# A change to a kernel

A Trainium2 kernel in raw Bass. Each change is traced through the code before it is run; then its result is given, and at the end why.

## The inputs

From the reference program:

~~~python
D_MODEL = 1024
BATCH = 1
SEQ = 512
DEPTH = 2
N_MIXERS = 2
N_A_LAYERS = (DEPTH + 1) // 2
N_B_LAYERS = DEPTH // 2
HG_EXPAND = 128
HG_HEADS = D_MODEL // HG_EXPAND
HG_KDIM = HG_EXPAND
HG_VDIM = D_MODEL // HG_HEADS
HG_CHUNK = 32
ATT_HEAD_DIM = 128
ATT_HEADS = D_MODEL // ATT_HEAD_DIM
DILATED_GROUPS = ((128, 1), (512, 4), (2048, 16))
N_GROUPS = len(DILATED_GROUPS)
ATT_QKV_COLS = N_GROUPS * 3 * ATT_HEADS * ATT_HEAD_DIM
ROPE_THETA = 500000.0
ROPE_DIM = ATT_HEAD_DIM // 4
D_FF = -(-(8 * D_MODEL) // (3 * 256)) * 256
NORM_EPS = 1e-6
ATT_HEADS_2 = 8
ATT_KV_HEADS = 2
ATT_HEAD_DIM_2 = 64
ATT_GROUP = ATT_HEADS_2 // ATT_KV_HEADS
WINDOW = 128
ATT_BLOCK = 128
ROPE_DIM_2 = ATT_HEAD_DIM_2 // 4
M_HEADS = 4
M_QK_DIM = 64
M_V_DIM = 128
M_CHUNK = 64
D_FF_2 = 4 * D_MODEL
EPS = 1e-6
ATT_Q_W = ATT_HEADS_2 * ATT_HEAD_DIM_2
ATT_KV_W = ATT_KV_HEADS * ATT_HEAD_DIM_2
M_QK_W = M_HEADS * M_QK_DIM
M_V_W = M_HEADS * M_V_DIM
D_IN = sum(IN_WIDTHS)
def setup_inputs(seed=0):
    out = dict(first_inputs(seed))
    for name, value in second_inputs(seed + 1).items():
        if name != "x":
            out[name + "_2"] = value
    return out
def setup_inputs(seed=0):
    import zlib
    import numpy as np
    out = dict(_drawn_inputs(seed))
    spreads = {}
    factors = {'norm_mix_2': 6.487,
     'att_q_norm_2': 8.0,
     'att_k_norm_2': 8.0,
     'att_sinks_2': 34.363,
     'm_head_norm_2': 8.0,
     'norm_ffn_2': 3.713}
    for name, (base, spread) in spreads.items():
        noise = np.random.default_rng([zlib.crc32(name.encode()), seed]).standard_normal(out[name].shape)
        drawn = base * np.exp(spread * noise) if base else spread * noise
        out[name] = jnp.asarray(drawn.astype(out[name].dtype))
    for name, factor in factors.items():
        out[name] = (out[name] * factor).astype(out[name].dtype)
    return out
~~~

## The kernel

This version passes the check below. Parts that the changes do not touch are left out, as marked.

~~~python
import concourse.bass as bass
import numpy as np
from concourse import mybir
from contextlib import ExitStack
F32 = mybir.dt.float32
F32R = mybir.dt.float32r
BF16 = mybir.dt.bfloat16
U16 = mybir.dt.uint16
I32 = mybir.dt.int32
ACT = mybir.ActivationFunctionType
ALU = mybir.AluOpType
AX = mybir.AxisListType.X
P = 128
S = 512
D = 1024
KT = D // P
TB = S // P
NEG = -1.0e30
EPS = 1e-6
HG_HEADS, HG_CHUNK = 8, 32
# ... lines 21 to 25 left out
SW_HEADS, SW_DIM = 8, 64
M_HEADS, M_CHUNK, M_DK = 4, 64, 64
FF2 = 4096
Z = {"q_a": 0, "k_a": 512, "v_a": 640, "q_m": 768, "k_m": 1024, "v_m": 1280, "o_m": 1792, "if": 2304, "gate": 2312}
ADA_BLOCKS = 12
ADA_FIRST = 4
SLOTS = 3
def constants():
# ... lines 34 to 39 left out
    mask32 = (s // HG_CHUNK == c // HG_CHUNK) & (s <= c)
# ... lines 41 to 50 left out
    first = {k: np.asarray(v, np.float32) for k, v in f.items()}
# ... lines 52 to 67 left out
    second = {k: np.asarray(v, np.float32) for k, v in g.items()}
# ... lines 69 to 96 left out
class Counts:
    def __init__(self, eng):
        self.eng, self.seen, self.given = eng, {}, {}
    def take(self, sem, n=1):
        self.seen[sem] = self.seen.get(sem, 0) + n
        self.eng.wait_ge(sem, self.seen[sem])
    def skip(self, sem, n):
        self.seen[sem] = self.seen.get(sem, 0) + n
    def at(self, sem):
        return self.seen.get(sem, 0)
    def give(self, ins, sem, n=1):
        ins.then_inc(sem, n)
        self.given[sem] = self.given.get(sem, 0) + n
    def made(self, sem, n):
        self.given[sem] = self.given.get(sem, 0) + n
    def own(self, sem):
        self.eng.wait_ge(sem, self.given[sem])
def gemm_plan():
    plan, order = {}, []
    def add(name, blocks, ktiles, evictor):
        chunks = -(-ktiles // 4)
        order.append(name)
        plan[name] = dict(blocks=blocks, chunks=chunks, ktiles=ktiles, evictor=evictor)
    def ffn1(l):
# ... lines 121 to 130 stand in the diff
    for p in range(4):
        add(f"at_qk{p}", 3, KT, "act")
    add("at_out", 2, KT, "dve")
    ffn1(1)
    for l in range(2):
# ... lines 136 to 146 left out
        g.update(c0=c, t0=t, inner0=inner, mine=freed[g["evictor"]], other=freed["dve" if g["evictor"] == "act" else "act"])
# ... lines 148 to 152 left out
def build(nc, a, out, where1, where2, where3, stop=None):
    plan, order, n_chunks = gemm_plan()
# ... lines 155 to 158 left out
    def sb(name, shape, dt=F32, stack=None):
        return (stack or ctx).enter_context(nc.sbuf_tensor(name, shape, dt))
    def sem(name):
        return ctx.enter_context(nc.semaphore(name))
    with ctx:
        hT = sb("hT", [P, KT, S])
        yT = sb("yT", [P, KT, S])
        u_hi, u_lo = sb("u_hi", [P, KT, S], F32R), sb("u_lo", [P, KT, S], F32R)
        w_hi = [sb(f"w_hi{i}", [P, 4, 512], F32R) for i in range(SLOTS)]
        with ExitStack() as room:
            raw = [sb(f"raw{i}", [P, 4, 512], F32, room) for i in range(SLOTS)]
        w_lo = [sb(f"w_lo{i}", [P, 4, 512], F32R) for i in range(SLOTS)]
        tmp = sb("tmp", [P, 8, S])
# ... lines 172 to 179 stand in the diff
            sel4, selk = sb("sel4", [P, 512], F32, room), sb("selk", [P, 2, P], F32, room)
        ada_raw = sb("ada_raw", [P, 2, 4, 512])
        ada_room = ExitStack()
        acc, mask32 = sb("acc", [P, 512], F32, ada_room), sb("mask32_sb", [P, P], F32, ada_room)
        with ExitStack() as room:
            hg_q, hg_f, hg_g = (sb(n, [P, 8, S], F32, room) for n in ("hg_q", "hg_f", "hg_g"))
            hg_v = sb("hg_v", [P, TB, D], F32, room)
            decay = sb("decay", [P, HG_HEADS, S // HG_CHUNK], F32, room)
# ... lines 188 to 210 left out
        hg_state = yT[:, 0:4, :].rearrange("p a (b c) -> p (a b) c", c=P)
# ... lines 212 to 220 left out
        G = ctx.enter_context(nc.psum_tensor("G", [P, 4, 512], F32))
        X = ctx.enter_context(nc.psum_tensor("X", [P, 4, 512], F32))
        s_raw = [sem(f"raw_landed{i}") for i in range(SLOTS)]
        s_hi, s_lo = sem("w_hi_ready"), sem("w_lo_ready")
        s_inner, s_tile = sem("inner_chunk_used"), sem("tile_summed")
        s_free = {"act": sem("act_freed_tile"), "dve": sem("dve_freed_tile")}
        s_in, s_con, s_con2 = sem("inputs_landed"), sem("masks_landed"), sem("rope_tables_landed")
        s_ada, s_ada_first = [sem("ada_landed0"), sem("ada_landed1")], sem("first_ada_landed1")
        s_astep, s_asum, s_mod = sem("ada_product_added"), sem("ada_summed"), sem("mod_ready")
        s_dve, s_act = sem("dve_order"), sem("act_order")
        s_sq, s_sqd, s_std = sem("square_ready"), sem("square_summed"), sem("std_ready")
        s_diag, s_spread = sem("rstd_on_diagonal"), sem("rstd_spread")
        s_yout, s_ysum, s_rstd = sem("half_y_copied"), sem("half_y_summed"), sem("rstd_ready")
        s_part, s_first, s_acc, s_mix = sem("half_tile_summed"), sem("first_square_ready"), sem("first_squares_added"), sem("mix_ready")
        s_h, s_n, s_uhi, s_u = sem("h_tile_ready"), sem("normed_tile_ready"), sem("u_hi_ready"), sem("u_ready")
        s_silu, s_ff, s_fhi, s_fr = sem("silu_ready"), sem("hidden_ready"), sem("hidden_hi_ready"), sem("hidden_split")
# ... lines 237 to 244 stand in the diff
        ws = {k: sem("window_" + k) for k in ("q_squares", "k_squares", "q_sums", "k_sums", "q_std", "k_std", "q_scaled", "q_rotated", "k_rotated", "k_spread", "k_ready",
                                              "scores", "maximum", "weights", "normalized", "transposed", "copied", "output", "done", "sinks")}
        s_gate = sem("gates_ready")
        at = {k: sem("attention_" + k) for k in ("rotated", "scores", "maximum", "weights", "transposed", "copied",
                                                 "output", "scaled", "output_transposed", "done")}
        s_rope1, s_res, s_out = sem("first_rope_done"), sem("result_ready"), sem("result_written")
# ... lines 251 to 260 left out
        LBC, HNG, MHN = 104, 112, 120
        NMIX, NFFN, QN, KN = 64, 80, 96, 98
        A1, C1, A2, C2 = 0, 8, 16, 24
        blk = lambda j: slice(j * P, (j + 1) * P)
# ... lines 265 to 287 left out
        def z_ended(T):
            if not 8 <= T - 1 < Z_TICKS:
                return None
            kind, b, s, m = z_tick(T - 1)
# ... lines 292 to 297 left out
            return 62 + 4 * h
        def heads_at(T, after):
            return [h for h in range(M_HEADS) if head_start(h) + after == T]
        def keys_of(i):
# ... lines 302 to 313 stand in the diff
        HEADS = set(TAILS.values())
        half = [slice(0, 256), slice(256, 512)]
        def half_tile(hf, m):
            return G[:, 2 * hf + m // 2, (m % 2) * 256:(m % 2) * 256 + 256]
# ... lines 318 to 344 left out
        def wait_used(eng, c):
            name, b, s = where_chunk[c]
            g = plan[name]
            if s < g["chunks"] - 1:
                eng.wait_ge(s_inner, g["inner0"] + b * (g["chunks"] - 1) + s + 1)
            else:
                eng.wait_ge(s_tile, g["t0"] + 4 * b + 4)
# ... lines 352 to 359 stand in the diff
                return one(a["attn_w_out"][0])
            if name == "at_v":
                return [(0, rows(a["attn_w_in"][0])[:, :, (b // 2) * 3 * D + 2 * D + (b % 2) * 512:][:, :, 0:512])]
            if name.startswith("at_qk"):
# ... lines 364 to 473 left out
        def _(act):
            n = Counts(act)
            sc = nc.scalar
            def split(name, b, s):
                g = plan[name]
                c = g["c0"] + b * g["chunks"] + s + 2
                if c >= n_chunks:
                    return
                slot = c % SLOTS
                act.wait_ge(s_raw[slot], landed(c))
                nk, w = extent(c)
                sc.copy(w_hi[slot][:, 0:nk, 0:w], raw[slot][:, 0:nk, 0:w]).then_inc(s_hi, 1)
            def linear(name, evict, after=None, bs=None):
                g = plan[name]
                for b in bs or blocks(name):
                    for s in range(g["chunks"] - 1):
                        split(name, b, s)
                    evict(g, b)
                    split(name, b, g["chunks"] - 1)
                    if after:
                        after(b)
            def evicted(g, b, m, *instructions):
                act.wait_ge(s_tile, b * 4 + (g["t0"] + m + 1))
                for f in instructions[:-1]:
                    f()
                instructions[-1]().then_inc(s_free["act"], 1)
# ... lines 500 to 517 left out
                    act.wait_ge(s_tile, g["t0"] + 4 + 2 * i + 2)
# ... lines 519 to 532 left out
                        act.wait_ge(s_tile, g["t0"] + m + 1)
# ... lines 534 to 670 left out
            def split_tiles(src, hi, s_done, ready=None):
                for k in range(KT):
                    if ready:
                        ready(k)
                    n.give(sc.copy(hi[:, k, :], src[:, k, :]), s_done)
# ... lines 676 to 678 left out
            for s in range(2):
                act.wait_ge(s_raw[s], 32)
                sc.copy(w_hi[s][:, :, :], raw[s][:, :, :]).then_inc(s_hi, 1)
            sc.sem_inc(s_free["act"], 4)
            def first_norm(l, q, ready, src):
                norm(ready, src)
                to_u(lambda k: mix[:, 32 * l + 16 * q + k:32 * l + 16 * q + k + 1],
# ... lines 686 to 712 stand in the diff
                    act.wait_ge(at["transposed"], t + 1)
                    nb, pt = w0 // P, att_pt[t % 2]
                    if i < TB - 1:
                        sc.copy(pt[:, 0:w0], X[:, 2, 0:w0])
                        ins = sc.copy(pt[0:32 * (i + 1), w0:w0 + 256], X[0:32 * (i + 1), 2, w0:w0 + 256])
# ... lines 718 to 720 left out
                for t in att_at(T, 1):
# ... lines 722 to 724 left out
                    sc.activation(att_p[t % 2][:, 0:w], X[:, t % 2, 0:w], ACT.Exp, bias=stat[:, c + 1:c + 2], scale=ATT_SCALE,
                                  accum_out=stat[:, c + 2:c + 3]).then_inc(at["weights"], 1)
                for t in att_at(T, 7):
                    if t % TB == TB - 1:
                        h = t // TB
                        act.wait_ge(at["output_transposed"], h + 1)
                        sc.copy(yT[:, h, :].rearrange("p (i a r) -> p i a r", i=TB, r=4), X[:, 3, :].rearrange("p (i r a) -> p i a r", i=TB, r=4)).then_inc(at["done"], 1)
# ... lines 732 to 748 left out
                    act.wait_ge(s_tile, plan["at_out"]["t0"])
# ... lines 750 to 771 left out
            def window(T, l):
# ... lines 773 to 776 left out
                for u in win_at(T, 1):
                    c = 12 * (u % 2)
                    n.take(ws["maximum"])
                    for a_ in range(2):
                        sc.activation(win_p[u % 2][:, 256 * a_:256 * a_ + 256], X[:, a_, 0:256], ACT.Exp,
                                      bias=stat[:, c + 2 + a_:c + 3 + a_], scale=SW_DIM ** -0.5, accum_out=stat[:, c + 4 + a_:c + 5 + a_])
# ... lines 783 to 829 left out
            def z_ticks(l):
                z_freed[0] = plan[f"z{l}"]["mine"] + 20
                for T in range(8, Z_TICKS):
# ... lines 833 to 838 left out
                        act.wait_ge(s_tile, plan[f"br{l}"]["t0"])
# ... lines 840 to 843 left out
                    if ended is not None and ended[0] != "br":
                        kind, b, m = ended
                        z_evict(l, kind, b, m)
                    kind, b, s, m = z_tick(T)
# ... lines 848 to 854 left out
            def z_evict(l, kind, b, m):
# ... lines 856 to 872 left out
                elif m < 2:
                    evicted(g, b, m, lambda: sc.copy(z_om[:, 2 + m, :], G[:, m, :]))
                else:
                    evicted(g, b, m, lambda: sc.activation(z_if[:, m - 2, :], G[0:4, m, :], ACT.Identity, bias=gbias[:, 2 * l + m - 2:2 * l + m - 1]))
# ... lines 877 to 897 stand in the diff
                    def gates(g, b):
                        for m in range(2):
                            act.wait_ge(s_tile, b * 4 + (g["t0"] + m + 1))
                            act.wait_ge(s_free["dve"], b * 4 + (g["mine"] - 1 + m))
                            sc.activation(fold(silu_g[:, m, :]), summed_tile(name, b, m), ACT.Silu).then_inc(s_silu, 1)
                        for m in range(2):
                            act.wait_ge(s_free["dve"], b * 4 + (g["mine"] + 3 + m))
                            sc.copy(hid_hi[:, b * 2 + m, :], hid_f[:, m, :]).then_inc(s_fhi, 1)
# ... lines 906 to 948 left out
        def _(dve):
            n = Counts(dve)
            v = nc.vector
            tt, ts, stt = v.tensor_tensor, v.tensor_scalar, v.scalar_tensor_tensor
            def link(ins):
                n.give(ins, s_dve)
                n.own(s_dve)
            def split(name, b, s):
                g = plan[name]
                c = g["c0"] + b * g["chunks"] + s + 2
                if c >= n_chunks:
                    return
                slot = c % SLOTS
                dve.wait_ge(s_hi, c + 1)
                nk, w = extent(c)
                tt(w_lo[slot][:, 0:nk, 0:w], raw[slot][:, 0:nk, 0:w], w_hi[slot][:, 0:nk, 0:w].bitcast(F32), ALU.subtract).then_inc(s_lo, 1)
            def linear(name, evict, after=None, bs=None):
                g = plan[name]
                for b in bs or blocks(name):
                    ada = ada_index(name, b)
                    for s in range(g["chunks"] - 1):
                        split(name, b, s)
                    if ada is not None:
                        ada_products(ada)
                    evict(g, b)
                    if ada is not None:
                        ada_add(ada)
                    split(name, b, g["chunks"] - 1)
                    if after is not None:
                        after(b)
            def evicted(g, b, m, f):
                dve.wait_ge(s_tile, b * 4 + (g["t0"] + m + 1))
# ... lines 981 to 988 stand in the diff
                        dve.wait_ge(s_ada_first, i * 16 + 16)
                    else:
                        dve.wait_ge(s_ada[1], i * 16 + (16 - 16 * ADA_FIRST))
                    for k in range(4):
                        c = cond[:, 4 * s + k:4 * s + k + 1]
                        if s == k == 0:
                            ins = ts(acc[:, :], ada_raw[:, 0, 0, :], c, None, ALU.mult)
                        else:
                            dve.wait_ge(s_astep, i * 8 + (4 * s + k))
                            ins = stt(acc[:, :], ada_raw[:, s, k, :], c, acc[:, :], ALU.mult, ALU.add)
                        ins.then_inc(s_astep, 1)
            def ada_add(i):
                dve.wait_ge(s_asum, i + 1)
                tt(mod[:, bass.ds(i * 4, 4)], X[:, 3, 0:4], cols_a[:, bass.ds(i * 4, 4)], ALU.add).then_inc(s_mod, 1)
# ... lines 1003 to 1017 left out
            def split_lo(src, hi, lo, s_done):
                for k in range(KT):
                    n.take(s_done)
                    n.give(tt(lo[:, k, :], src[:, k, :], hi[:, k, :].bitcast(F32), ALU.subtract), s_u)
            parts = [0]
            def boundary(name):
                g = plan[name]
                s0 = g["chunks"] - 2
                c0, summed = residual(name), name.startswith("ffn_out")
# ... lines 1027 to 1048 left out
                def reciprocal(hf):
                    n.take(s_std)
                    j = slice(2 * hf, 2 * hf + 2)
                    n.give(v.reciprocal(rstd[:, 1, j], rstd[:, 0, j]), s_rstd)
                def scaled(hf, i):
# ... lines 1054 to 1070 left out
                        dve.wait_ge(s_tile, g["t0"] + 4 + 2 * i + 2)
# ... lines 1072 to 1081 left out
                        dve.wait_ge(s_tile, g["t0"] + 4 + 2 * i + 2)
# ... lines 1083 to 1087 left out
                def normed(hf, k):
# ... lines 1089 to 1172 left out
            def mixing(l, q):
                m0, c0, g0 = 48 * l + 24 * q, 32 * l + 16 * q, 32 * l + 16 * q
                stt(mix[:, c0:c0 + 8], mod[:, m0 + 8:m0 + 16], 1.0, cols_b[:, g0:g0 + 8], ALU.add, ALU.mult)
                return stt(mix[:, c0 + 8:c0 + 16], mod[:, m0 + 16:m0 + 24], 1.0, cols_b[:, g0 + 8:g0 + 16], ALU.add, ALU.mult)
# ... lines 1177 to 1193 left out
            for s in range(2):
                dve.wait_ge(s_hi, s + 1)
                tt(w_lo[s][:, :, :], raw[s][:, :, :], w_hi[s][:, :, :].bitcast(F32), ALU.subtract).then_inc(s_lo, 1)
            ada_add(0)
            for i in range(1, ADA_FIRST):
                ada_products(i)
                if i == 1:
                    norm_tail()
                ada_add(i)
# ... lines 1203 to 1263 stand in the diff
                c_a = float(np.float32(6.28125))
                c_b = float((np.array([two_pi - c_a], np.float32).view(np.uint32) & np.uint32(0xFFFFF000)).view(np.float32)[0])
                c_c = float(np.float32(two_pi - c_a - c_b))
                magic = float(1.5 * 2 ** 23)
# ... lines 1268 to 1406 left out
            def k_end(h):
                pr = h // 2
                for j in range(TB):
                    ins = ts(tmp[:, 3, blk(j)], z_km[:, j, pr * P:(pr + 1) * P], mcol[:, 16 + 4 * j + h:17 + 4 * j + h], None, ALU.mult)
                n.give(ins, ms["k_end"])
# ... lines 1412 to 1458 left out
            def z_ticks(l):
                for T in range(8, Z_TICKS):
# ... lines 1461 to 1471 left out
                    kind, b, s, m = z_tick(T)
# ... lines 1473 to 1487 left out
            def copy_out(g, b):
                for m in range(4):
                    evicted(g, b, m, lambda: v.tensor_copy(yT[:, b * 4 + m, :], G[:, m, :]))
            def add_out(dst):
                def f(g, b):
                    for m in range(4):
# ... lines 1494 to 1506 stand in the diff
                        mixing(1, 0)
                        n.give(mixing(1, 1), s_mix)
                    elif name in ("at_out", "ffn_out11"):
                        v.sem_inc(s_mix, 1)
# ... lines 1511 to 1513 left out
                elif name.startswith("ffn_in"):
                    l, hf = int(name[-2]), int(name[-1])
                    fr, fhi, silu = n.at("fr"), n.at("fhi"), n.at("silu")
                    def product(g, b):
                        for m in range(2):
                            dve.wait_ge(s_silu, b * 2 + (silu + m + 1))
                            v.sem_inc(s_free["dve"], 1)
# ... lines 1521 to 1523 left out
                        for m in range(2):
                            dve.wait_ge(s_fhi, b * 2 + (fhi + m + 1))
                            dve.wait_ge(s_free["dve"], b * 4 + (g["mine"] + 3 + m))
                            tt(hid_lo[:, b * 2 + m, :], hid_f[:, m, :], hid_hi[:, b * 2 + m, :].bitcast(F32), ALU.subtract).then_inc(s_fr, 1)
# ... lines 1528 to 1580 left out
        def _(pe):
            n = Counts(pe)
            mm, tr = nc.tensor.matmul, nc.tensor.transpose
            def linear(name, x_hi, x_lo, tiles=None, x0=lambda b: 0, after=None, tick=None):
                g = plan[name]
                other = "dve" if g["evictor"] == "act" else "act"
                if name not in HEADS and name != "at_out":
                    pe.wait_ge(s_free[other], g["other"])
                for b in blocks(name):
                    if name in HEADS and b == 0:
                        head(name, x_hi, x_lo, tiles)
                    elif name in TAILS and b == 1:
                        tail(name, x_hi, x_lo)
                    else:
                        plain(name, b, x_hi, x_lo, tiles, x0, range(1 if name == "at_out" and b == 0 else 0, g["chunks"]), tick=tick)
                    ada = ada_index(name, b)
                    if ada is not None:
                        ada_sum(ada)
                    if after is not None:
                        after(b)
            OUT_TICKS = (100, 102, 104, 106)
            def plain(name, b, x_hi, x_lo, tiles, x0, chunks, ms=range(4), tick=None):
                g = plan[name]
                for s in chunks:
# ... lines 1605 to 1608 left out
                    for m in ms:
# ... lines 1610 to 1616 left out
                        for part in (spec if isinstance(spec, list) else [None]):
                            for k in range(nk):
# ... lines 1619 to 1622 left out
                                for iw, ix in PASSES:
                                    first = kk == 0 and (iw, ix) == (0, 0) and (part is None or part is spec[0])
# ... lines 1625 to 1717 left out
            def head(name, x_hi, x_lo, tiles):
                g = plan[name]
                other = "dve" if g["evictor"] == "act" else "act"
                kind = kind_before[name]
# ... lines 1722 to 1773 left out
            def ada_sum(i):
                pe.wait_ge(s_astep, i * 8 + 8)
                if not isinstance(i, int) or i > 0:
                    pe.wait_ge(s_mod, i)
                for q in range(4):
                    ins = mm(X[:, 3, q:q + 1], acc[:, blk(q)], ones[:, 0:1], start=True, stop=True, skip_group_check=True)
                ins.then_inc(s_asum, 1)
# ... lines 1781 to 1793 left out
            def transposes(out_bank, src, count, sem_, dst0=0):
                for j in range(count):
                    ins = tr(out_bank[:, blk(dst0 + j)], src(j), ident)
                if sem_ is not None:
                    n.give(ins, sem_)
                return ins
# ... lines 1800 to 1802 left out
            for k in range(KT):
                if k == 4:
                    n.take(s_h, 1)
                transposes((G if k < 4 else X)[:, k % 4, :], lambda j: x_view[:, j, blk(k)], TB, p2d)
            n.take(s_h, 7)
            ada_sum(0)
# ... lines 1809 to 1849 stand in the diff
                    pe.wait_ge(at["scaled"], t + 1)
                    if i == 0 and h:
                        pe.wait_ge(at["done"], h)
                    ins = tr(X[:, 3, blk(i)], att_o[t % 2], ident)
                    if i == TB - 1:
                        ins.then_inc(at["output_transposed"], 1)
                for t in att_at(T, 0):
# ... lines 1857 to 1861 left out
                    if t >= 2:
                        pe.wait_ge(at["scaled"], t - 1)
# ... lines 1864 to 2019 left out
            def u_ready():
                operand[name] = (s_u, n.at(s_u))
                n.skip(s_u, KT * (2 if name in HEADS else 1))
            n.skip(s_fr, 2)
            fr = [0]
            def token_tiles(b, m):
# ... lines 2026 to 2028 left out
            def z_tiles(b, m):
# ... lines 2030 to 2032 left out
                    return [(m, (0, 512), (0, 512))]
                if b == 3 and m < 2:
                    return [(2 * m + j, (0, 256), (256 * j, 256 * j + 256)) for j in range(2)]
                if b == 4 and m >= 2:
# ... lines 2037 to 2051 stand in the diff
                    if hf == 0:
                        u_ready()
                    linear(name, u_hi, u_lo)
                    operand[f"ffn_out{l}{hf}"] = (s_fr, n.at(s_fr))
                    n.skip(s_fr, FF1_TILES[hf])
# ... lines 2057 to 2098 left out
def make(nc, inputs, stop=None):
    first, second, m = constants()
# ... lines 2101 to 2104 left out
    arrays.update(in_con1=con1, in_con2=con2, in_masks=masks)
# ... lines 2106 to 2118 left out
~~~

## The check

Each version is built for the chip and then run in the instruction-level simulator with its race detector on. The run must end, and the outputs must be finite and agree with the reference within bounds. A version can fail by a data race, a semaphore race, a deadlock, NaN or inf, wrong values, a read of memory that it has not written, or a refusal by the build. The simulator fills memory that was never written with NaN and refuses most reads of bytes that still belong to an earlier tile.

## Change 1, to the kernel above

~~~diff
--- before.py
+++ after.py
@@ -121,10 +121,7 @@
         for half, n in enumerate(FF1_TILES):
             add(f"ffn_in{l}{half}", n // 2, KT, "dve")
             add(f"ffn_out{l}{half}", 2, n, "dve")
-    add("hg_q", 2, KT, "act")
-    add("hg_f", 2, KT, "act")
-    add("hg_v", 2, KT, "act")
-    add("hg_g", 2, KT, "act")
+    add("hg", 8, KT, "act")
     add("hg_out", 2, KT, "dve")
     ffn1(0)
     add("at_v", 6, KT, "act")
@@ -172,8 +169,9 @@
         con1 = sb("con1", [P, max(v[1] for v in where1.values())])
         cols_a, cols_b = sb("cols_a", [P, P]), sb("cols_b", [P, P])
         mod, mix, cond, lbc = sb("mod", [P, 96]), sb("mix", [P, 64]), sb("cond", [P, KT]), sb("lbc", [P, 3, KT])
-        sinks, gbias, stat = sb("sinks", [P, 16]), sb("gbias", [4, 4]), sb("stat", [P, 24])
-        rstd = sb("rstd", [P, 3, TB])
+        sinks, stat = sb("sinks", [P, 16]), sb("stat", [P, 24])
+        last_columns = sb("rstd_and_gate_bias", [P, 16])
+        rstd, gbias = last_columns[:, 0:3 * TB].rearrange("p (a j) -> p a j", a=3), last_columns[0:M_HEADS, 12:16]
         with ExitStack() as room:
             masks = sb("masks", [P, max(v[1] for v in where3.values())], U16, room)
             cosT, sinT = sb("cosT", [P, S], F32, room), sb("sinT", [P, S], F32, room)
@@ -237,8 +235,8 @@
         d2p, d2a = sem("dve_made_for_pe"), sem("dve_made_for_act")
         a2d, a2p = sem("act_made_for_dve"), sem("act_made_for_pe")
         p2d, p2a = sem("pe_made_for_dve"), sem("pe_made_for_act")
-        hs = {k: sem("hgrn_" + k) for k in ("scores", "masked", "k_end", "k_end_transposed", "k_end_copied", "updates",
-                                            "states", "output", "squares", "std", "normed", "transposed", "done")}
+        hs = {k: sem("hgrn_" + k) for k in ("logs", "sums", "decays", "ready", "scores", "masked", "k_end", "k_end_transposed", "k_end_copied", "updates",
+                                            "states", "output", "squares", "std", "normed", "transposed", "scaled", "done")}
         ms = {k: sem("mlstm_" + k) for k in ("softplus", "rows", "rows_exp", "columns", "columns_copied", "k_transposed", "k_copied", "exponents", "weights_exp",
                                              "q_alone", "k_end", "scores", "decay", "weights", "q_decayed", "updates", "states",
                                              "output", "squares", "variance", "std", "normed", "transposed", "done")}
@@ -302,12 +300,22 @@
             return (i - 1, i) if i else (0,)
         def m_bank(c):
             return (2, c // 2) if c % 2 else (c // 6, c // 2 % 3)
-        def decay_heads(name, b):
-            first = {"hg_f": -2, "hg_v": 2, "hg_g": 6}[name] + 2 * b
-            return range(first, first + 2) if 0 <= first < HG_HEADS else ()
+        HG, HG_TICKS = (("q", 0), ("f", 0), ("v", 0), ("f", 1), ("q", 1), ("v", 1), ("g", 0), ("g", 1)), 64
+        HG_LOGS, HG_SCANS, HG_EXPS, HG_READY = ((17, 18), (33, 35)), (19, 20, 36, 37), (20, 21, 37, 38), (21, 22, 41, 42)
+        HG_ADA = {ADA_FIRST: (1, 2, 4), ADA_FIRST + 1: (5, 6, 8), ADA_FIRST + 2: (9, 10, 12), ADA_FIRST + 3: (13, 14, 16),
+                  ADA_FIRST + 4: (17, 18, 20), ADA_FIRST + 5: (26, 27, 28), ADA_FIRST + 6: (31, 32, 33), ADA_FIRST + 7: (44, 45, 46)}
+        def hg_start(h):
+            return 24 + 5 * h if h < 4 else 31 + 4 * h
+        def hg_back(h):
+            return hg_start(h) + (7 if 4 <= h < 7 else 5)
+        def hg_at(T, after):
+            return [h for h in range(HG_HEADS) if hg_start(h) + after == T]
+        def hg_pair(ticks, T):
+            return range(2 * ticks.index(T), 2 * ticks.index(T) + 2) if T in ticks else ()
+        def hg_landed(kind, h):
+            return plan["hg"]["mine"] + 4 * HG.index((kind, h // 4)) + h % 4 + 1
         def ada_index(name, b):
-            first = {"hg_q": ADA_FIRST, "hg_f": ADA_FIRST + 2, "hg_v": ADA_FIRST + 4, "hg_g": ADA_FIRST + 6,
-                     "ffn_in00": ADA_FIRST + 7, "ffn_out00": ADA_FIRST + 13, "ffn_in01": ADA_FIRST + 15}
+            first = {"ffn_in00": ADA_FIRST + 7, "ffn_out00": ADA_FIRST + 13, "ffn_in01": ADA_FIRST + 15}
             return first[name] + b if name in first and (name, b) != ("ffn_in00", 0) else None
         TAILS = {"hg_out": "ffn_in00", "ffn_out01": "at_v", "at_out": "ffn_in10", "ffn_out11": "z0",
                  "mo0": "ff_in00", "ff_out01": "z1", "mo1": "ff_in10"}
@@ -352,8 +360,9 @@
         def source(name, s, b, k0, k1):
             rows = lambda w: w.rearrange("(t p) n -> p t n", p=P)[:, k0:k1, :]
             one = lambda w, n=512, off=0: [(0, rows(w)[:, :, bass.ds(b * 512 + off, n)])]
-            if name in ("hg_q", "hg_f", "hg_v", "hg_g"):
-                return one(a["hgrn_w_in"][0], off=D * ("hg_q", "hg_f", "hg_v", "hg_g").index(name))
+            if name == "hg":
+                kind, hf = HG[b]
+                return [(0, rows(a["hgrn_w_in"][0])[:, :, bass.ds(D * "qfvg".index(kind) + 512 * hf, 512)])]
             if name == "hg_out":
                 return one(a["hgrn_w_out"][0])
             if name == "at_out":
@@ -686,27 +695,61 @@
                      lambda k: mod[:, 48 * l + 24 * q + k:48 * l + 24 * q + k + 1])
             def h_ready(k):
                 n.take(s_h)
-            def hgrn_sigmoids(name, b):
-                for h in decay_heads(name, b):
-                    if h == 0:
-                        act.wait_ge(s_free["act"], plan["hg_f"]["mine"] + 8)
-                    else:
-                        n.take(d2a)
-                    sc.activation(tmp[:, 0, :], hg_f[:, h, :], ACT.Sigmoid)
-                    n.give(sc.activation(tmp[:, 1, :], hg_f[:, h, :], ACT.Sigmoid, scale=-1.0), a2d)
-            def hgrn():
-                for h in range(-1, HG_HEADS + 1):
-                    if h + 1 < HG_HEADS:
-                        n.take(hs["k_end_transposed"])
-                        n.give(sc.copy(tmp[:, 1, :], G[:, 1, :]), hs["k_end_copied"])
-                    if 0 <= h < HG_HEADS:
-                        n.take(hs["output"])
-                        for j in range(TB):
-                            ins = sc.activation(tmp[:, 4, blk(j)], G[:, 2, blk(j)], ACT.Square, accum_out=stat[:, j:j + 1])
-                        n.give(ins, hs["squares"])
-                        n.own(hs["squares"])
-                        n.give(sc.activation(rstd[:, 0, :], stat[:, 0:TB], ACT.Sqrt, bias=EPS, scale=1.0 / P), hs["std"])
-                n.take(hs["done"], HG_HEADS)
+            def hgrn(T):
+                Dc, Di = (lambda h: hg_g[:, h % 4, :]), (lambda h: hg_g[:, 4 + h % 4, :])
+                for hf in range(2):
+                    four = slice(4 * hf, 4 * hf + 4)
+                    if T == HG_LOGS[hf][0]:
+                        if hf:
+                            n.take(hs["ready"], 4)
+                        act.wait_ge(s_free["act"], hg_landed("f", 4 * hf + 3))
+                        n.give(sc.activation(yT[:, 4:8, :], hg_f[:, four, :], ACT.Sigmoid, scale=-1.0), s_act)
+                        n.own(s_act)
+                        n.give(sc.activation(hg_f[:, four, :], hg_f[:, four, :], ACT.Sigmoid), s_act)
+                    elif T == HG_LOGS[hf][1]:
+                        n.own(s_act)
+                        for h in range(4 * hf, 4 * hf + 4):
+                            n.give(sc.activation(hg_f[:, h, :], hg_f[:, h, :], ACT.Ln, scale=lbc[:, 1, h:h + 1], bias=lbc[:, 0, h:h + 1]), hs["logs"])
+                for h in hg_pair(HG_EXPS, T):
+                    n.take(hs["sums"])
+                    sc.activation(Dc(h), hg_f[:, h, :], ACT.Exp)
+                    n.give(sc.activation(Di(h), hg_f[:, h, :], ACT.Exp, scale=-1.0), hs["decays"])
+                for h in [h for h in range(HG_HEADS) if hg_back(h) == T]:
+                    n.take(hs["transposed"])
+                    n.give(sc.activation(hg_q[:, h, :], X[:, 1, :], ACT.Identity, scale=cols_a[:, HNG + h:HNG + h + 1]), hs["scaled"])
+                for h in hg_at(T, 0):
+                    n.take(hs["k_end_transposed"])
+                    n.give(sc.copy(tmp[:, 1, :], X[:, 3, :]), hs["k_end_copied"])
+                for h in hg_at(T, 3):
+                    n.take(hs["output"])
+                    for j in range(TB):
+                        ins = sc.activation(tmp[:, 4, blk(j)], X[:, 0, blk(j)], ACT.Square, accum_out=stat[:, j:j + 1])
+                    n.give(ins, hs["squares"])
+                    n.own(hs["squares"])
+                    n.give(sc.activation(rstd[:, 0, :], stat[:, 0:TB], ACT.Sqrt, bias=EPS, scale=1.0 / P), hs["std"])
+            def hg_evict(b, m):
+                kind, hf = HG[b]
+                if kind == "q":
+                    evicted(plan["hg"], b, m, lambda: sc.activation(hg_q[:, 4 * hf + m, :], G[:, m, :], ACT.Silu))
+                elif kind == "f":
+                    evicted(plan["hg"], b, m, lambda: sc.copy(hg_f[:, 4 * hf + m, :], G[:, m, :]))
+                elif kind == "v":
+                    evicted(plan["hg"], b, m, lambda: sc.copy(hg_v[:, m, 512 * hf:512 * hf + 512], G[:, m, :]))
+                else:
+                    if (hf, m) == (0, 0):
+                        n.take(hs["ready"], 4)
+                    evicted(plan["hg"], b, m, lambda: sc.activation(hg_g[:, 4 * hf + m, :], G[:, m, :], ACT.Silu))
+            def hg_ticks():
+                for T in range(HG_TICKS + 1):
+                    hgrn(T)
+                    if T and (T - 1) % 8 // 4 == 1:
+                        hg_evict((T - 1) // 8, (T - 1) % 4)
+                    if T < HG_TICKS and T % 4 == 2:
+                        split("hg", T // 8, T % 8 // 4)
+                act.wait_ge(s_tile, plan["hg_out"]["t0"])
+                for k in range(KT):
+                    n.take(hs["done"])
+                    n.give(sc.copy(u_hi[:, k, :], hg_g[:, k, :]), s_uhi)
             def attention(T):
                 for t in att_at(T, 2):
                     i, w0 = t % TB, att_width(t % TB)[0]
@@ -877,21 +920,8 @@
             first_norm(0, 0, h_ready, hT)
             for name in order:
                 l = int(name[-2]) if name.startswith(("ffn", "ff_")) else 0
-                if name == "hg_q":
-                    linear(name, lambda g, b: [evicted(g, b, m, lambda: sc.activation(hg_q[:, b * 4 + m, :], G[:, m, :], ACT.Silu)) for m in range(4)])
-                elif name == "hg_f":
-                    linear(name, lambda g, b: [evicted(g, b, m, lambda: sc.copy(hg_f[:, b * 4 + m, :], G[:, m, :])) for m in range(4)],
-                           after=lambda b: hgrn_sigmoids("hg_f", b))
-                elif name == "hg_v":
-                    linear(name, lambda g, b: [evicted(g, b, m, lambda: sc.copy(hg_v[:, m, bass.ds(b * 512, 512)], G[:, m, :])) for m in range(4)],
-                           after=lambda b: hgrn_sigmoids("hg_v", b))
-                elif name == "hg_g":
-                    linear(name, lambda g, b: [evicted(g, b, m, lambda: sc.activation(hg_g[:, b * 4 + m, :], G[:, m, :], ACT.Silu)) for m in range(4)],
-                           after=lambda b: hgrn_sigmoids("hg_g", b))
-                    n.made(s_free["act"], plan["hg_g"]["mine"] + 8)
-                    n.own(s_free["act"])
-                    hgrn()
-                    split_tiles(hg_g, u_hi, s_uhi)
+                if name == "hg":
+                    hg_ticks()
                 elif name in TAILS:
                     norm_tail(name)
                 elif name.startswith("ffn_in"):
@@ -981,8 +1011,8 @@
                 f().then_inc(s_free["dve"], 1)
             def nothing(g, b):
                 pass
-            def ada_products(i):
-                for s in range(2):
+            def ada_products(i, parts=range(2)):
+                for s in parts:
                     if s == 0:
                         dve.wait_ge(s_ada[0], i * 16 + 16)
                     elif isinstance(i, int) and i < ADA_FIRST:
@@ -1203,61 +1233,79 @@
             dve.wait_ge(s_mod, ADA_FIRST)
             link(stt(mix[:, 0:8], mod[:, 8:16], 1.0, cols_b[:, 0:8], ALU.add, ALU.mult))
             to_u(hT)
-            def hgrn_decays(name, b):
-                F, K, F1, Dc, Di = (tmp[:, i, :] for i in (2, 1, 3, 4, 5))
-                for h in decay_heads(name, b):
-                    if h == 0:
-                        link(v.memset(F1, 0.0))
-                    n.take(a2d)
-                    ts(F, tmp[:, 0, :], lbc[:, 1, h:h + 1], lbc[:, 0, h:h + 1], ALU.mult, ALU.add)
-                    link(ts(K, K, lbc[:, 1, h:h + 1], None, ALU.mult))
-                    link(v.tensor_copy(F1[:, ::HG_CHUNK], F[:, ::HG_CHUNK]))
-                    link(v.memset(F[:, ::HG_CHUNK], 0.0))
-                    link(v.tensor_tensor_scan(Dc, F, F1, 0.0, ALU.mult, ALU.add))
-                    v.reciprocal(Di, Dc)
-                    v.tensor_copy(decay[:, h, :], Dc[:, HG_CHUNK - 1::HG_CHUNK])
-                    link(tt(hg_q[:, h, :], hg_q[:, h, :], Dc, ALU.mult))
-                    link(tt(hg_f[:, h, :], K, Di, ALU.mult))
-                    if h < HG_HEADS - 1:
-                        v.sem_inc(d2a, 1)
-                        n.made(d2a, 1)
-            def hgrn():
-                dve.wait_ge(s_free["act"], plan["hg_g"]["mine"] + 8)
+            def hgrn(T):
                 chunks = lambda t: t.rearrange("p (n c) -> p n c", c=HG_CHUNK)
                 by4 = lambda t: t.rearrange("p (j c) -> p j c", j=TB)
-                def k_end(h):
+                if T == HG_LOGS[0][0]:
+                    link(v.memset(tmp[:, 6, :], 1.0))
+                    link(v.memset(tmp[:, 6, ::HG_CHUNK], 0.0))
+                for h in hg_pair(HG_SCANS, T):
+                    n.take(hs["logs"])
+                    n.give(v.tensor_tensor_scan(hg_f[:, h, :], tmp[:, 6, :], hg_f[:, h, :], 0.0, ALU.mult, ALU.add), hs["sums"])
+                for h in hg_pair(HG_READY, T):
+                    Dc, Di = hg_g[:, h % 4, :], hg_g[:, 4 + h % 4, :]
+                    n.take(hs["decays"])
+                    dve.wait_ge(s_free["act"], hg_landed("q", h))
+                    v.tensor_copy(decay[:, h, :], Dc[:, HG_CHUNK - 1::HG_CHUNK])
+                    tt(hg_q[:, h, :], hg_q[:, h, :], Dc, ALU.mult)
+                    n.give(stt(hg_f[:, h, :], yT[:, 4 + h % 4, :], lbc[:, 1, h:h + 1], Di, ALU.mult, ALU.mult), hs["ready"])
+                for h in hg_at(T, 0):
+                    n.take(hs["scores"])
+                    n.give(tt(by4(tmp[:, 2 + h % 2, :]), by4(X[:, 2, :]), mask32[:, :].unsqueeze(1).broadcast_to([P, TB, P]), ALU.mult), hs["masked"])
+                for h in hg_at(T, 1):
+                    n.take(hs["updates"])
+                    link(v.tensor_copy(hg_state[:, 1, :], X[:, 0, 0:P]))
+                    for c in range(1, 15):
+                        ins = stt(hg_state[:, c + 1, :], hg_state[:, c, :], decay[:, h, c:c + 1], X[:, c % 4, blk(c // 4)], ALU.mult, ALU.add)
+                        if c < 14:
+                            link(ins)
+                    n.give(ins, hs["states"])
+                for i, (first, second, summed) in HG_ADA.items():
+                    if T in (first, second):
+                        ada_products(i, (0,) if T == first else (1,))
+                for h in hg_at(T, 4):
+                    n.take(hs["std"])
+                    link(v.reciprocal(rstd[:, 1, :], rstd[:, 0, :]))
+                    if h:
+                        n.take(hs["transposed"])
+                    n.give(tt(by4(tmp[:, 5, :]), by4(X[:, 0, :]), rstd[:, 1, :].unsqueeze(2).broadcast_to([P, TB, P]), ALU.mult), hs["normed"])
+                for h in hg_at(T, -1):
                     if h:
                         n.take(hs["k_end_transposed"])
-                    n.give(tt(chunks(tmp[:, 0, :]), chunks(hg_f[:, h, :]),
-                              decay[:, h, :].unsqueeze(2).broadcast_to([P, 16, HG_CHUNK]), ALU.mult), hs["k_end"])
-                k_end(0)
-                for h in range(-1, HG_HEADS + 1):
-                    if 0 <= h < HG_HEADS:
-                        n.take(hs["updates"])
-                        link(v.tensor_copy(hg_state[:, 1, :], X[:, 0, 0:P]))
-                        for c in range(1, 15):
-                            ins = stt(hg_state[:, c + 1, :], hg_state[:, c, :], decay[:, h, c:c + 1],
-                                      X[:, c % 4, blk(c // 4)], ALU.mult, ALU.add)
-                            if c < 14:
-                                link(ins)
-                        n.give(ins, hs["states"])
-                    if h + 1 < HG_HEADS:
-                        n.take(hs["scores"])
-                        n.give(tt(by4(tmp[:, 2 + (h + 1) % 2, :]), by4(G[:, 0, :]),
-                                  mask32[:, :].unsqueeze(1).broadcast_to([P, TB, P]), ALU.mult), hs["masked"])
-                    if h + 2 < HG_HEADS:
-                        k_end(h + 2)
-                    if h >= 1:
-                        n.take(hs["transposed"])
-                        n.give(stt(hg_g[:, h - 1, :], G[:, 3, :], cols_a[:, HNG + h - 1:HNG + h], hg_g[:, h - 1, :],
-                                   ALU.mult, ALU.mult), hs["done"])
-                    if 0 <= h < HG_HEADS:
-                        n.take(hs["std"])
-                        link(v.reciprocal(rstd[:, 1, :], rstd[:, 0, :]))
-                        n.give(tt(by4(tmp[:, 5, :]), by4(G[:, 2, :]), rstd[:, 1, :].unsqueeze(2).broadcast_to([P, TB, P]), ALU.mult),
-                               hs["normed"])
+                    n.own(hs["ready"])
+                    n.give(tt(chunks(tmp[:, 0, :]), chunks(hg_f[:, h, :]), decay[:, h, :].unsqueeze(2).broadcast_to([P, 16, HG_CHUNK]), ALU.mult),
+                           hs["k_end"])
+                for i, (first, second, summed) in HG_ADA.items():
+                    if T == summed:
+                        ada_add(i)
+            def hg_gated(h):
+                n.take(hs["scaled"])
+                dve.wait_ge(s_free["act"], hg_landed("g", h))
+                n.give(tt(hg_g[:, h, :], hg_q[:, h, :], hg_g[:, h, :], ALU.mult), hs["done"])
+            def hg_lower(k):
+                n.take(s_uhi)
+                n.give(tt(u_lo[:, k, :], hg_g[:, k, :], u_hi[:, k, :].bitcast(F32), ALU.subtract), s_u)
+            def hg_ticks():
+                for T in range(HG_TICKS):
+                    hgrn(T)
+                    if T == 47:
+                        dve.wait_ge(s_mod, ADA_BLOCKS)
+                        mixing(0, 0)
+                        n.give(mixing(0, 1), s_mix)
+                    elif T == 57:
+                        for h in range(4):
+                            hg_gated(h)
+                    if T % 4 == 3:
+                        split("hg", T // 8, T % 8 // 4)
+                for h in range(4, 7):
+                    hg_gated(h)
                 n.own(hs["done"])
-                split_lo(hg_g, u_hi, u_lo, s_uhi)
+                for k in range(4):
+                    hg_lower(k)
+                hg_gated(7)
+                n.own(hs["done"])
+                for k in range(4, KT):
+                    hg_lower(k)
             def rope_tables():
                 n.take(s_con, 64)
                 two_pi = 2 * np.pi
@@ -1494,13 +1542,8 @@
                         evicted(g, b, m, lambda: tt(dst[:, b * 4 + m, :], dst[:, b * 4 + m, :], G[:, m, :], ALU.add))
                 return f
             for name in order:
-                if name in ("hg_q", "hg_f", "hg_v", "hg_g"):
-                    linear(name, nothing, after=None if name == "hg_q" else lambda b: hgrn_decays(name, b))
-                    if name == "hg_g":
-                        dve.wait_ge(s_mod, ADA_BLOCKS)
-                        mixing(0, 0)
-                        n.give(mixing(0, 1), s_mix)
-                        hgrn()
+                if name == "hg":
+                    hg_ticks()
                 elif name in TAILS:
                     if name == "ffn_out01":
                         dve.wait_ge(s_mod, 24)
@@ -1809,41 +1852,45 @@
             norm()
             for i in range(1, ADA_FIRST):
                 ada_sum(i)
-            def hgrn():
-                pe.wait_ge(s_free["act"], plan["hg_g"]["mine"] + 8)
-                for h in range(-1, HG_HEADS + 1):
-                    if 0 <= h < HG_HEADS:
-                        n.take(hs["k_end_copied"])
-                        for c in range(15):
-                            r = slice(32 * (c % 4), 32 * (c % 4) + 32)
-                            ins = mm(X[:, c % 4, blk(c // 4)], tmp[r, 1, blk(c // 4)], hg_v[r, c // 4, blk(h)],
-                                     start=True, stop=True, skip_group_check=True)
-                        n.give(ins, hs["updates"])
-                    if h >= 1:
-                        n.take(hs["normed"])
-                        if h >= 2:
-                            n.take(hs["done"])
-                        transposes(G[:, 3, :], lambda j: tmp[:, 5, blk(j)], TB, hs["transposed"])
-                    if h + 1 < HG_HEADS:
-                        if h >= 0:
-                            n.take(hs["masked"])
-                        for j in range(TB):
-                            ins = mm(G[:, 0, blk(j)], hg_f[:, h + 1, blk(j)], hg_q[:, h + 1, blk(j)], start=True, stop=True, skip_group_check=True)
-                        n.give(ins, hs["scores"])
-                        n.take(hs["k_end"])
-                        transposes(G[:, 1, :], lambda j: tmp[:, 0, blk(j)], TB, hs["k_end_transposed"])
-                    if 0 <= h < HG_HEADS:
-                        n.take(hs["states"])
-                        if h == HG_HEADS - 1:
-                            n.take(hs["masked"])
-                        for j in range(TB):
-                            mm(G[:, 2, blk(j)], tmp[:, 2 + h % 2, blk(j)], hg_v[:, j, blk(h)], start=j == 0, stop=False, skip_group_check=True)
-                        for c in range(1, 16):
-                            r = slice(32 * (c % 4), 32 * (c % 4) + 32)
-                            ins = mm(G[r, 2, blk(c // 4)], hg_q[:, h, 32 * c:32 * c + 32], hg_state[:, c, :],
-                                     start=False, stop=c == 15, skip_group_check=True, tile_position=(0, 32 * (c % 4)))
-                        n.give(ins, hs["output"])
-                n.take(hs["done"])
+            def hgrn(T):
+                for h in hg_at(T, 0):
+                    n.take(hs["ready"])
+                    for j in range(TB):
+                        ins = mm(X[:, 2, blk(j)], hg_f[:, h, blk(j)], hg_q[:, h, blk(j)], start=True, stop=True, skip_group_check=True)
+                    n.give(ins, hs["scores"])
+                    n.take(hs["k_end"])
+                    pe.wait_ge(s_mod, max(i for i, t in HG_ADA.items() if t[2] < T) + 1)
+                    transposes(X[:, 3, :], lambda j: tmp[:, 0, blk(j)], TB, hs["k_end_transposed"])
+                for h in hg_at(T, 1):
+                    n.take(hs["k_end_copied"])
+                    n.take(hs["masked"])
+                    back = sum(hg_back(e) < T for e in range(HG_HEADS))
+                    if back:
+                        pe.wait_ge(hs["scaled"], back)
+                    if h % 4 == 0:
+                        pe.wait_ge(s_free["act"], hg_landed("v", h + 3))
+                    for c in range(15):
+                        r = slice(32 * (c % 4), 32 * (c % 4) + 32)
+                        ins = mm(X[:, c % 4, blk(c // 4)], tmp[r, 1, blk(c // 4)], hg_v[r, c // 4, blk(h)],
+                                 start=True, stop=True, skip_group_check=True)
+                    n.give(ins, hs["updates"])
+                for h in hg_at(T, 3):
+                    n.take(hs["states"])
+                    for j in range(TB):
+                        mm(X[:, 0, blk(j)], tmp[:, 2 + h % 2, blk(j)], hg_v[:, j, blk(h)], start=j == 0, stop=False, skip_group_check=True)
+                    for c in range(1, 16):
+                        r = slice(32 * (c % 4), 32 * (c % 4) + 32)
+                        ins = mm(X[r, 0, blk(c // 4)], hg_q[:, h, 32 * c:32 * c + 32], hg_state[:, c, :],
+                                 start=False, stop=c == 15, skip_group_check=True, tile_position=(0, 32 * (c % 4)))
+                    n.give(ins, hs["output"])
+                for h in [h for h in range(HG_HEADS) if hg_back(h) == T]:
+                    n.take(hs["normed"])
+                    transposes(X[:, 1, :], lambda j: tmp[:, 5, blk(j)], TB, hs["transposed"])
+                for i, (first, second, summed) in HG_ADA.items():
+                    if T == summed:
+                        ada_sum(i)
+            def hg_tiles(b, m):
+                return [(m, (0, 512), (0, 512))] if HG[b][0] == "v" else None
             def attention(T):
                 for t in att_at(T, 6):
                     h, i = divmod(t, TB)
@@ -2037,15 +2084,13 @@
                     return (256 + 4 * (m - 2), 260 + 4 * (m - 2))
                 return None
             for name in order:
-                if name in ("hg_q", "hg_f", "hg_v", "hg_g"):
-                    if name == "hg_q":
-                        u_ready()
-                    linear(name, u_hi, u_lo, token_tiles if name == "hg_v" else None)
-                    if name == "hg_g":
-                        hgrn()
-                elif name in ("hg_out", "at_out"):
-                    if name == "hg_out":
-                        u_ready()
+                if name == "hg":
+                    u_ready()
+                    linear(name, u_hi, u_lo, hg_tiles, tick=hgrn)
+                elif name == "hg_out":
+                    u_ready()
+                    linear(name, u_hi, u_lo, tick=lambda t: hgrn(HG_TICKS + t))
+                elif name == "at_out":
                     linear(name, u_hi, u_lo)
                 elif name.startswith("ffn_in"):
                     l, hf = int(name[-2]), int(name[-1])
~~~

### Trace

1. Hunks in order.
   - `gemm_plan`: four projections become `hg`, 8 blocks of 2 chunks.
   - `gbias` moves into columns 12:16 of the `rstd` tensor.
   - `hs` gains `logs`, `sums`, `decays`, `ready`, `scaled`.
   - Tick tables and helpers replace `decay_heads`; `ada_index` loses the hg names.
   - `source` reads the block order from `HG`.
   - ACT: `hgrn(T)`, `hg_evict`, `hg_ticks`, using hg_q, hg_f, hg_g, yT 4:8, tmp 1 and 4, and X banks 0, 1, 3.
   - ACT dispatch now calls `hg_ticks`.
   - `ada_products` takes `parts`.
   - DVE: `hgrn(T)`, `hg_gated`, `hg_lower`, `hg_ticks`, using tmp 0, 2, 3, 5, 6 and X banks 0 to 3; its dispatch follows.
   - PE: `hgrn(T)` in X instead of G, interleaved as a tick of `linear`; its dispatch follows.

2. `rstd`/`gbias`: columns 0:12 as [P,3,4], and `last_columns[0:M_HEADS, 12:16]` is [4,4]. They are disjoint, and the shapes match `gbias[:, 2 * l + m - 2:...]`. Space shrinks slightly.

3. Evictions. `if T and (T - 1) % 8 // 4 == 1` gives block b at T=8b+5..8b+8. So q0 is 5..8, f0 13..16, v0 21..24, f1 29..32, q1 37..40, v1 45..48, g0 53..56, g1 61..64. Sigmoids at 17 and 33 follow f0 and f1, each behind `hg_landed("f", 4 * hf + 3)`.

4. Can the second sigmoid overwrite yT 4:8 while heads 0..3 still read it? `ready` for heads 0..3 is given at DVE T=21 and 22, and ACT does `n.take(hs["ready"], 4)` at 33. That closes the read. The Exp of heads 4, 5 into hg_g 0 and 4 comes at 37, behind the same wait. g0 overwrites hg_g at 53 after `if (hf, m) == (0, 0): n.take(hs["ready"], 4)`, a total of 8. The state view uses yT 0:4, so it is disjoint from 4:8.

5. Arithmetic: Ln(lbc1·sigmoid + lbc0), then the scan `mask*state + log` with tmp 6 zero at every 32nd column, restarting each chunk. Exp gives the product and Exp of the negative its inverse. K is sigmoid(-f) times lbc1 times the inverse, as before. Values agree in form.

6. Head times: `hg_start` gives 24, 29, 34, 39, 47, 51, 55, 59. `hg_back` gives 29, 34, 39, 44, 54, 58, 62, 64. Head 0: k_end at 23, `ready` from 21, scores at 24, updates at 25 with v0 landed at 24, states at 25, output at 27, normed at 28, transposed at 29. Each wait has an earlier producer. Head 4: v1's last tile is evicted at ACT T=48, and PE waits `hg_landed("v", 7)` at its tick 48. ACT's waits up to it are k_end_transposed from PE 47 and `s_tile` for the tiles of PE ticks 46 and 47, so no cycle shows.

7. Ada columns live in X[:,3,0:4]. Sums fall at 4, 8, 12, 16, 20, 28, 33, 46. The sum at 28 follows PE's take of head 0's states at 27. The transposes into bank 3 at 29 wait `s_mod` at 11 (i=9 has t[2]=28 only for index 5, see next). Correction: ADA_FIRST+5 is i=9, so the wait is for 10, which `ada_add(9)` supplies at DVE T=28. Closed; nothing loops back, since DVE does the add before it needs head 1's scores at 29.

8. Bank 1: transposed output is read by ACT into hg_q (`scaled`). Updates overwrite bank 1 at start+1. Head 6 updates at 56: `back` counts 29, 34, 39, 44, 54, so `scaled` ≥ 5 covers head 4. The head 4 transposes at 54 stand after PE took head 5's states at 54. Bank 1 is guarded.

9. Bank 0: output sits in `X[:, 0, :]`, read by ACT squares (start+3) and DVE's normed product (start+4). The next head's updates write `X[:, c % 4, blk(c // 4)]`, bank 0 for c=0, 4, 8, 12, at its start+1. What orders the DVE read before that write? For head 1, normed(0) is DVE T=28 and masked(1) is T=29. PE at 30 does `n.take(hs["masked"])`, so DVE's queue order carries it.

10. Heads 4 and 5, spacing 4: normed(4) is T=51 and masked(5) is also T=51. In DVE's `hgrn(T)` the `hg_at(T, 0)` loop comes first and gives `masked`. Only later does `hg_at(T, 4)` take `std`, compute the reciprocal, link, take `transposed` and read X bank 0. PE at T=52 waits:
    - k_end_copied = 6: ACT T=51, resting on PE's transposes at 51 and DVE's k_end(5) at 50;
    - masked = 6: before normed(4);
    - `scaled` ≥ 4: heads 0..3;
    - no `v` wait, as h%4=1.
    PE first takes normed(4) at its back tick 54. So nothing here puts the DVE read of bank 0 before the matmuls.

11. Could the surrounding GEMM order it? Tile 52 needs its weight chunk, index 13 in hg, whose low half DVE splits at index 11, T=47. G tiles are freed by ACT, whose block 5 evictions end at 48. `s_mod` 12 dates from T=46. ACT's split at T=50 depends on a raw slot that DVE last used near T=39. None passes DVE T=51. PE's chunk and tile wait lines are partly left out, but from the DVE side no increment after normed(4) exists before k_end or states of later heads. states(5) itself needs the updates in question.

12. ACT's squares in bank 0 at T=50 precede its copy at 51, so k_end_copied covers those. The gap is the DVE read alone. It repeats for heads 5/6 (normed at 55, updates at 56) and 6/7 (59, 60). The read is of the same bank and quadrants that TensorE writes, which the Trainium skill's PSUM page names as a collision and asks to guard with a semaphore by bank. The intervening tile of G matmuls may give time, but no order.

13. The end. Head 7's transposes come in `hgrn(HG_TICKS + t)` under hg_out's first tile, while u_hi needs ACT past T=64. Whether `tick` precedes the operand wait is in left-out lines; no verdict rests on it. DVE's gating of 4..6, then 7, matches `done` order 0..7, and `s_uhi` is taken in k order. tmp 5 reuse is guarded by `transposed`; head 5's normed at 55 follows head 4's back at 54.

14. Weighing: values, ready/decay reuse, ada columns and bank 1 hold by named waits. The unordered pair is DVE's `tt(by4(tmp[:, 5, :]), by4(X[:, 0, :]), ...)` of head 4 against PE's updates of head 5 into X bank 0, since `masked` is given ahead of it in the same tick. That is expected to be reported as a data race; a deadlock at head 7 is only a possibility behind unseen lines.

Verdict before the run: it fails with a data race (chance of passing: 17 in 100).

### Result

The version failed with a data race.

~~~text
PsumBankConflict: PSUM bank conflict (core 0): PE WRITE(X) and the earlier DVE READ(X) both use PSUM bank 4, partitions 0-31, and nothing orders them: the earlier instruction is DVE instruction #291 and engine PE is only synchronized with DVE instructions through #289.
Prior Instruction I-4257 : DVE TensorTensor wait:S[hgrn_transposed]>=4 out=[dt.float32@tmp_set+2560:[[4096, 128], [1, 512]]] in=[dt.float32@X_set:[[2048, 128], [1, 512]], dt.float32@rstd_and_gate_bias_set+4:[[16, 128], [1, 4], [0, 128]]] op=AluOpType.mult  update:S[hgrn_normed]++1
Current Instruction I-9188 :  PE Matmult wait:S[hgrn_scaled]>=4 out=[dt.float32@X_set:[[2048, 128], [1, 128]]] in=[dt.float32@hg_v_set+640:[[4096, 32], [1, 128]], dt.float32@tmp_set+512:[[4096, 32], [1, 128]]] start_tensor_calc=True stop_tensor_calc=True tile_size=(32, 128) tile_position=(0, 0) 
~~~

## Trying a fix

Step 10 found it: DVE #291, I-4257, is head 4's normed read of bank 0; I-9188 is head 5's update, covered only through #289. PE needs `normed`. Likely also a deadlock: head 7's transposes stand behind `linear`'s `s_free` wait, while ACT takes `transposed` before its last eviction.

~~~diff
--- before.py
+++ after.py
@@ -1868,4 +1868,6 @@
                     if back:
                         pe.wait_ge(hs["scaled"], back)
+                    if h:
+                        pe.wait_ge(hs["normed"], h)
                     if h % 4 == 0:
                         pe.wait_ge(s_free["act"], hg_landed("v", h + 3))
@@ -2090,5 +2092,6 @@
                 elif name == "hg_out":
                     u_ready()
-                    linear(name, u_hi, u_lo, tick=lambda t: hgrn(HG_TICKS + t))
+                    hgrn(HG_TICKS)
+                    linear(name, u_hi, u_lo)
                 elif name == "at_out":
                     linear(name, u_hi, u_lo)
~~~

The wait for `normed` at h puts each read of bank 0 before the next head's updates. For heads 5, 6, 7 it needs DVE ticks 51, 55, 59, whose `transposed` counts 4, 5, 6 come from PE ticks 44, 54, 58, so no cycle arises. Running tick 64 before `linear` frees ACT's last eviction; later ticks are empty. The left-out tick numbering, earlier users of `yT` and `tmp`, and Ln's accuracy remain risks. Chance of passing: 77 in 100.

The patched version passed the check.

The run confirms the two hunks together; it was not on a chip. The `normed` wait cures the race and gives up the overlap of a head's updates with the previous head's normalization, which was open only for the updates of heads 5 to 7; for heads 1 to 4 `masked` already ordered the two. The `hgrn(HG_TICKS)` hunk, taken out of `hg_out`'s first tile, is unproven: no run tested it alone, no run showed the deadlock, and that guess rests on the left-out lines that count up `freed`, from which the printed `g.update` fills `g["other"]`.

## Why change 1 failed

The rule is the message's bank ordering, and the Trainium skill's PSUM page agrees: a TensorE write with a VectorE read in one bank and quadrant collides. The earlier kernel was protected because it kept the output in `G` bank 2 and the updates in `X`. The chip is exposed: a late DVE would read overwritten output, and an overlap raises the collision error. Not run there.

The trace in hindsight. Step 10 decided it, with step 12 naming the remaining pairs. Step 11 is false in "no increment after normed(4) exists before k_end or states of later heads": DVE runs `split("hg", 6, 0)` at T=51 after `hgrn(51)` and increments `s_lo`, before head 6's `k_end` at T=54. That chunk has index 14, for the tiles from T=56, so it does not order T=52 and the conclusion stands. Step 2's "Space shrinks slightly" is unsupported: 48 + 16 bytes before, 64 after, with rounding not printed. Step 4 is inexact in "The Exp of heads 4, 5 into hg_g 0 and 4": head 4 writes `hg_g` 0 and 4, and head 5 writes 1 and 5; the same wait covers both. Step 7's first 11 was corrected to 10 there. Step 13 left the `hg_out` order to left-out lines and passed over the `s_free` wait printed in `linear`. The patched version runs head 7's transposes before that wait, so its pass does not settle whether the tick would have hung.

To carry over. When two uses of a PSUM bank are moved onto one tick schedule with uneven spacing, recompute at the tightest spacing which instruction gives each semaphore the next writer waits on, and whether the last reader of the bank stands before or after it.
